# A change to a kernel

A Trainium2 kernel in Tile. Each change is traced through the code before it is run; then its result is given, and at the end why.

## The inputs

From the reference program:

~~~python
D_MODEL = 1024
BATCH = 1
SEQ = 512
DEPTH = 1
MEM_LEN = 256
EPS = 1e-6
NEG_INF = -1e30
BIG = 1e30
NSA_HEADS = 16
NSA_GROUPS = 4
NSA_HPG = NSA_HEADS // NSA_GROUPS
NSA_DH = 64
NSA_SCALE = NSA_DH ** -0.5
CMP_BLOCK = 32
CMP_STRIDE = 16
CMP_HIDDEN = 128
SEL_BLOCK = 64
SEL_TOPK = 16
N_LOCAL_FORCED = 2
WINDOW = 512
SEL_QBLOCK = 32
WIN_QBLOCK = 128
ML_HEADS = 4
ML_DH = 128
ML_CHUNK = 64
CONV_WIDTH = 4
MEM_HEADS = 4
MEM_DH = 128
MEM_SCALE = MEM_DH ** -0.5
D_FF = -(-8 * D_MODEL // (3 * 256)) * 256
N_BRANCH = 3
NSA_Q = NSA_HEADS * NSA_DH
NSA_KV = NSA_GROUPS * NSA_DH
ML_W = ML_HEADS * ML_DH
MEM_W = MEM_HEADS * MEM_DH
IN_SPLITS = (NSA_Q, 6 * NSA_KV, 3 * NSA_HEADS, 3 * ML_W, 2 * ML_HEADS, ML_W, MEM_W, N_BRANCH * D_MODEL)
IN_WIDTH = NSA_Q + 6 * NSA_KV + 3 * NSA_HEADS + 3 * ML_W + 2 * ML_HEADS + ML_W + MEM_W + N_BRANCH * D_MODEL
DEPTH_2 = 2
N_MIXERS = 2
POOL_WINDOWS = (2, 4, 8, 16)
N_POOL_GROUPS = len(POOL_WINDOWS)
CONV_KERNEL = 31
LN_EPS = 1e-5
def setup_inputs(seed=0):
    out = dict(first_inputs(seed))
    for name, value in second_inputs(seed + 1).items():
        if name != "x":
            out[name + "_2"] = value
    return out
def setup_inputs(seed=0):
    import zlib
    import numpy as np
    out = dict(_drawn_inputs(seed))
    spreads = {}
    factors = {'cmp_pe_k': 64.0,
     'ml_conv_b': 16.502,
     'g_mem': 4.814,
     'pool_b_2': 5.307,
     'conv_b_pw1_2': 8.0,
     'conv_b_dw_2': 4.986,
     'conv_ln_g_2': 3.067,
     'conv_ln_b_2': 8.0,
     'conv_b_pw2_2': 5.831,
     'cmp_w1_k': 3.752,
     'cmp_w2_k': 3.827,
     'cmp_pe_v': 8.0,
     'ml_head_g': 7.723}
    for name, (base, spread) in spreads.items():
        noise = np.random.default_rng([zlib.crc32(name.encode()), seed]).standard_normal(out[name].shape)
        drawn = base * np.exp(spread * noise) if base else spread * noise
        out[name] = __import__('jax').numpy.asarray(drawn.astype(out[name].dtype))
    for name, factor in factors.items():
        out[name] = (out[name] * factor).astype(out[name].dtype)
    return out
~~~

## The kernel

This version passes the check below. Parts that the changes do not touch are left out, as marked.

~~~python
from contextlib import ExitStack
import concourse.bass as bass
import concourse.tile as tile
from concourse import mybir
from concourse._compat import with_exitstack
from concourse.masks import make_identity
F32 = mybir.dt.float32
F32R = mybir.dt.float32r
BF16 = mybir.dt.bfloat16
AF = mybir.ActivationFunctionType
OP = mybir.AluOpType
AX = mybir.AxisListType
# ... lines 13 to 15 left out
D = 1024
KD = 8
NF = 22
NEG = -1.0e30
EPS = 1e-6
# ... lines 21 to 40 left out
class Mix:
    def __init__(self, units, gen, n, drain=False):
        self.units, self.gen, self.n, self.drain = [u for u in units if u is not None], gen, n, drain
class Side:
    def __init__(self, gen, n=None):
        self.gen, self.n = gen, n
class Emit:
# ... lines 48 to 63 left out
    def _split(self, i):
# ... lines 65 to 73 left out
        fn = lambda: self.nc.vector.tensor_tensor(out=lo[:, 0:n], in0=r, in1=hi[:, 0:n].bitcast(F32), op=OP.subtract)
        if self.lag:
            self.lows.append([i, self.lag, fn])
# ... lines 77 to 82 left out
    def add(self, items):
        self.units = []
        for it in items:
            for u in it.units if isinstance(it, Mix) else [it]:
                self.units += u.units if isinstance(u, Group) else [u] if isinstance(u, WUnit) else []
        self.items = items
# ... lines 89 to 102 left out
    def defer(self, n, fn):
        self.deferred.append([n, fn])
# ... lines 105 to 121 left out
    def steps(self, units):
        for u in units:
            gens = []
            for i, v in enumerate(u.units if isinstance(u, Group) else [u]):
                self.advance(self.cur, 0 if i else self.SPLIT_AHEAD)
                self.low(self.cur)
                gens.append(v.use(*self.sp.pop(self.cur)))
# ... lines 129 to 139 left out
    def pull(gen, n):
        k = 0
        while n is None or k < n:
            try:
                next(gen)
# ... lines 145 to 147 left out
    def run(self):
        self.cur = 0
        for it in self.items:
            if isinstance(it, (WUnit, Group)):
                self.pull(self.steps([it]), None)
            elif isinstance(it, Mix):
                total = sum(u.kt for u in it.units)
                done = at = 0
                for _ in self.steps(it.units):
                    at += 1
                    want = at * it.n // total
                    self.pull(it.gen, want - done)
                    done = want
                if it.drain:
                    self.pull(it.gen, None)
            elif isinstance(it, Side):
                self.pull(it.gen, it.n)
            else:
                it()
        self.flush()
class Model:
    def __init__(self, ctx, tc, a, out):
        self.ctx, self.tc, self.nc, self.a, self.out = ctx, tc, tc.nc, a, out
        self.base = ctx.enter_context(tc.tile_pool(name="base", bufs=1))
        self.stage = ctx.enter_context(tc.tile_pool(name="stage", bufs=1))
        self.em = Emit(self.nc, self.stage)
        self.xh = [None] * KD
        self.xl = [None] * KD
        self.mqk, self.qm, self.qs, self.sg, self.so, self.sqk = {}, {}, {}, {}, {}, {}
        self.y = [None] * KD
        self.o = [None, None]
        self.ps_tn = None
    def vec(self, name, i=0):
        o = VOFF[name] + i
        return self.vecs[:, o:o + 1]
    def mm(self, out, lhsT, rhs, start, stop):
        self.nc.tensor.matmul(out, lhsT, rhs, start=start, stop=stop)
    def mm3(self, out, a_hi, a_lo, b_hi, b_lo, start, stop):
        self.mm(out, a_hi, b_hi, start, False)
        self.mm(out, a_hi, b_lo, False, False)
        self.mm(out, a_lo, b_hi, False, stop)
    def proj(self, out, hi, lo, xh, xl, k0=0, start=True, stop=True):
        kt = hi.shape[1]
        for k in range(kt):
            self.mm3(out, hi[:, k, :], lo[:, k, :], xh[k0 + k], xl[k0 + k],
                     start and k == 0, stop and k == kt - 1)
            yield
    def split(self, hi, lo, src, scale=None):
        nc = self.nc
        if scale is None:
            nc.scalar.copy(hi, src)
            nc.vector.tensor_tensor(out=lo, in0=src, in1=hi.bitcast(F32), op=OP.subtract)
        else:
            nc.scalar.activation(out=hi, in_=src, func=AF.Copy if isinstance(scale, float) else AF.Identity,
                                 scale=scale)
            nc.vector.scalar_tensor_tensor(out=lo, in0=src, scalar=scale, in1=hi.bitcast(F32),
                                           op0=OP.mult, op1=OP.subtract)
    def xslot(self, k):
        self.xh[k] = self.base.tile([P, S], F32R, tag=f"xh{k}", name=f"xh{k}")
        self.xl[k] = self.base.tile([P, S], F32R, tag=f"xl{k}", name=f"xl{k}")
        return self.xh[k], self.xl[k]
    def sq_acc(self, src, m):
        nc = self.nc
        if m == 0:
            self.acc = [self.np.tile([P, S], F32, tag="acc", name="acc", bufs=2), None]
            nc.scalar.activation(out=self.acc[0], in_=src, func=AF.Square)
        else:
            t = self.np.tile([P, S], F32, tag="sq", name="sq", bufs=2)
            nc.scalar.activation(out=t, in_=src, func=AF.Square)
            if m < KD - 1:
# ... lines 218 to 228 stand in the diff
                                  bias=self.eps_t if eps == EPS else self.lneps_t)
        self.newton(R[:, 0:n], y, ps, dim * eps, 1.0 / dim)
    def rstd(self, acc, n=S, eps=EPS, dim=D, out=None, ps=None):
        acc = acc if isinstance(acc, list) else [acc]
        ps = self.pmm.tile([P, S], F32, tag="mm", name="ps_n") if ps is None else ps
        for i, t in enumerate(acc):
            self.mm(ps[:, 0:n], self.ones, t, i == 0, i == len(acc) - 1)
        R = out if out is not None else self.np.tile([P, S], F32, tag="R", name="R", bufs=2)
        self.rsqrt(R, ps[:, 0:n], n, dim, eps)
        return R
    def norm_tile(self, m, x, g, gi, acc=True):
        hi, lo = self.xslot(m)
        self.split(hi, lo, x, self.vec(g, gi))
        if acc:
            self.sq_acc(x, m)
    def set_R(self):
        nc = self.nc
        nc.vector.tensor_tensor(out=self.acc[0], in0=self.acc[0], in1=self.acc[1], op=OP.add)
        self.R = self.rstd(self.acc[0])
    def tok_sums(self, ps, c, srcs, first=True, last=True):
        for j, t in enumerate(srcs):
            for i in range(4):
                self.mm(ps[:, c + i:c + i + 1], t[:, i * P:(i + 1) * P], self.ones[:, 0:1], first and j == i == 0,
                        last and j == len(srcs) - 1 and i == 3)
    def tok_rsqrt(self, v, eps, dim):
        y = self.np.tile([P, 4], F32, tag="ty", name="ty", bufs=2)
        R = self.np.tile([P, 4], F32, tag="tR", name="tR", bufs=2)
        self.nc.scalar.activation(out=y, in_=v, func=AF.Abs_reciprocal_sqrt, scale=1.0 / dim,
                                  bias=self.eps_t if eps == EPS else self.lneps_t)
        self.newton(R, y, v, dim * eps, 1.0 / dim)
        return R
    def tok_start(self, pool=None):
        self.ps_tn = pool.tile([P, S], F32, tag="sc", name="ps_tn") if pool else \
            self.pmm.tile([P, S], F32, tag="mm", name="ps_tn")
        self.tok_sums(self.ps_tn, 0, [self.acc[0]], last=False)
        t = self.np.tile([P, 4], F32, tag="ty", name="warm", bufs=2)
        self.nc.scalar.activation(out=t[:, 0:1], in_=self.eps_t, func=AF.Abs_reciprocal_sqrt)
    def tok_rstd(self):
        if self.ps_tn is None:
            self.tok_start()
        self.tok_sums(self.ps_tn, 0, self.acc[1:], first=False)
        R = self.tok_rsqrt(self.ps_tn[:, 0:4], EPS, D)
        self.ps_tn = None
        return R
    def spread(self, R):
        ps = self.pmm.tile([P, S], F32, tag="mm", name="ps_r")
        for i in range(4):
            self.mm(ps[:, i * P:(i + 1) * P], R[:, i:i + 1].to_broadcast([P, P]), self.ident, True, True)
        return ps
    def ffn_items(self, win, wdn, evict, r_at, at=None):
        nc = self.nc
        st, late = {}, []
        hh, hl = [None] * NF, [None] * NF
        def f_units(f):
            def gate(hi, lo):
                ps = self.pmm.tile([P, S], F32, tag="mm", name="ps_g")
                yield from self.proj(ps, hi, lo, self.xh, self.xl)
                st["g", f] = ps
            def up(hi, lo):
                ps = self.pmm.tile([P, S], F32, tag="mm", name="ps_u")
                yield from self.proj(ps, hi, lo, self.xh, self.xl)
                if "R" in st:
                    act(ps)
                else:
                    late.append(lambda: act(ps))
            def act(ps):
                t = self.fp.tile([P, S], F32, tag="ft", name="ft", bufs=2)
                nc.vector.tensor_tensor(out=t, in0=st.pop(("g", f)), in1=self.R, op=OP.mult)
# ... lines 297 to 299 left out
                nc.vector.tensor_tensor(out=u, in0=ps, in1=self.R, op=OP.mult)
# ... lines 301 to 306 left out
        def d_units(half):
            items = []
            f0 = half * 11
            for mp in range(4):
                for kp, (k0, k1) in enumerate(((0, 6), (6, 11))):
                    for m in (2 * mp, 2 * mp + 1):
# ... lines 313 to 319 left out
                        items.append(WUnit(wdn[half, m][:, k0 * P:k1 * P], k1 - k0, P, use))
            return items
        def norm():
            self.set_R()
            st["R"] = self.R
# ... lines 325 to 327 left out
        items = [lambda: self.em.defer(r_at, norm), Group(us[0:3])] + us[3:4] + ([at] if at else []) + us[4:]
# ... lines 329 to 344 left out
    def post_norm(self, y, g, g_next, pools=()):
        nc = self.nc
        R = self.tok_rstd()
        for fn in pools:
            fn()
        R = self.spread(R)
        t = [None] * KD
        for m in range(KD + 1):
            if m < KD:
                t[m] = self.fp.tile([P, S], F32, tag="ft", name="ft", bufs=2)
                nc.vector.scalar_tensor_tensor(out=t[m], in0=y[m], scalar=self.vec(g, m), in1=R,
# ... lines 356 to 362 left out
        self.em.defer(9, self.squares)
# ... lines 364 to 366 left out
    def out_items(self):
        y = [None] * KD
        items = []
        for m in range(KD):
            def use(hi, lo, m=m):
                pool, tag = (self.psc, "sc") if m < 3 else (self.pmm, "mm")
                ps = pool.tile([P, S], F32, tag=tag, name="ps_o")
                if m == KD - 1:
                    self.em.defer(4, lambda: self.tok_start(self.psc))
# ... lines 376 to 379 left out
            items.append(WUnit(self.a["wo"][m], KD, P, use))
        return [Group(items[0:3])] + items[3:] + [lambda: self.post_norm(y, "g_post_mix", "g_pre_ffn", self.psum8)]
    def ffn1(self):
        nc = self.nc
        y = [None] * KD
        def evict(half, m, ps):
# ... lines 386 to 388 left out
            else:
                nc.vector.tensor_tensor(out=y[m], in0=y[m], in1=ps, op=OP.add)
                self.sq_acc(y[m], m)
                if m == KD - 2:
                    self.em.defer(2, self.tok_start)
        items = self.ffn_items(self.a["f1in"], self.a["f1dn"], evict, 40)
        return items + [lambda: self.post_norm(y, "g_post_ffn", "norm_g")]
    def pool_items(self, g_next, gi_next):
        nc, a = self.nc, self.a
        st, zp, zt = {}, {}, {}
        def z_unit(g):
            def use(hi, lo):
                zp[g] = [self.pmm.tile([P, 2, 256], F32, tag="mm", name="ps_z") for _ in range(2)]
# ... lines 402 to 408 left out
        def prep():
            st["R"] = self.tok_rstd()
# ... lines 411 to 419 left out
        def z_evict(g):
            for b in range(2):
# ... lines 422 to 424 left out
                for t in range(2):
                    nc.scalar.activation(out=zh[:, t, :], in_=zp[g][b][:, t, :], func=AF.Identity,
                                         scale=st["R"][:, 2 * b + t:2 * b + t + 1])
                for t in range(2):
                    nc.vector.scalar_tensor_tensor(out=zl[:, t, :], in0=zp[g][b][:, t, :],
                                                   scalar=st["R"][:, 2 * b + t:2 * b + t + 1],
                                                   in1=zh[:, t, :].bitcast(F32), op0=OP.mult, op1=OP.subtract)
        def window(g):
# ... lines 433 to 456 left out
            for m in ms:
                nc.vector.scalar_tensor_tensor(out=self.x[m], in0=ps[m], scalar=st["sc"][:, m:m + 1], in1=self.x[m],
                                               op0=OP.mult, op1=OP.add)
                hi, _ = self.xslot(m)
# ... lines 461 to 471 left out
        return [u[0], u[1], prep, u[2], ev(0), ev(1), u[3], bi(0, 1), wn(0), ev(2), bi(2, 3), wn(1), ev(3), bi(4, 5), wn(2), bi(6, 7), wn(3),
                lambda: self.em.defer(9, self.squares)]
    def load_band(self):
        self.band = []
        for g in range(4):
# ... lines 477 to 480 left out
            self.band.append((bw, bn))
    def wide(self, tag, dt):
        return self.fp.tile([P, 544], dt, tag=tag, name=tag, bufs=13)
    def conv_items(self, g_next, gi_next):
# ... lines 485 to 491 left out
        def g_use(hi, lo, m):
# ... lines 493 to 495 left out
            nc.vector.tensor_tensor(out=t, in0=ps, in1=self.R, op=OP.mult)
# ... lines 497 to 499 left out
            nc.vector.tensor_tensor(out=u, in0=st["a"], in1=self.R, op=OP.mult)
# ... lines 501 to 509 left out
        def taps(m, n_pe):
# ... lines 511 to 520 left out
            for i in range(n_pe):
                kk = 31 - n_pe + i
                while len(diag) < AHEAD and order:
# ... lines 524 to 528 left out
                    diag.append((gh, gl))
# ... lines 530 to 556 left out
        def all_taps():
            for _ in range(LAG):
                yield
            for m in range(KD):
                for i, _ in enumerate(taps(m, NPE[m])):
# ... lines 562 to 603 left out
        items = [prep]
# ... lines 605 to 607 left out
        gen = all_taps()
        for m in range(KD):
            pair = [WUnit(a["pw1"][2 * m], KD, P, a_use),
                    WUnit(a["pw1"][2 * m + 1], KD, P, lambda hi, lo, m=m: g_use(hi, lo, m))]
            if m == 0:
                items += [lambda: self.em.defer(12, self.set_R), Group(pair)]
            else:
                items.append(Mix(pair, gen, 15))
        items.append(Side(gen))
        items.append(ln)
        pw2 = []
        for m in range(KD):
            def use(hi, lo, m=m):
                ps = self.pmm.tile([P, S], F32, tag="mm", name="ps_c")
                yield from self.proj(ps, hi, lo, [st["h", k] for k in range(KD)], [st["l", k] for k in range(KD)])
                self.em.defer(1, lambda: done(ps, m)) if m < KD - 1 else done(ps, m)
            pw2.append(WUnit(a["pw2"][m], KD, P, use))
        return items + [Group(pw2[0:3])] + pw2[3:]
    def final_tile(self, m):
# ... lines 627 to 633 left out
        def turn():
# ... lines 635 to 644 left out
        if m < KD - 1:
            self.em.defer(4, turn)
        else:
            self.turn = turn
        if m == KD - 2:
            self.em.defer(5, self.tok_start)
    def final_items(self):
        nc = self.nc
        def fin():
            self.em.flush()
            R = self.tok_rstd()
            self.turn()
            for i in range(4):
                r = R[:, i:i + 1]
                for hf in range(2):
                    o = self.o[hf][i]
                    n = S - hf * P
                    if i % 2:
                        nc.scalar.activation(out=o[:, 0:n], in_=o[:, 0:n], func=AF.Identity, scale=r)
                    else:
                        nc.vector.tensor_scalar(out=o[:, 0:n], in0=o[:, 0:n], scalar1=r, scalar2=None, op0=OP.mult)
                    if hf:
                        nc.vector.tensor_scalar(out=o[:, n:], in0=self.last[:, i, :], scalar1=r, scalar2=None,
                                                op0=OP.mult)
                    nc.sync.dma_start(out=self.out[i * P:(i + 1) * P, hf * S:(hf + 1) * S], in_=o)
        return [fin]
    def mem_load(self):
        nc, a = self.nc, self.a
        self.mt = self.t0.tile([P, KD, 256], F32, name="memraw")
        for hf in range(2):
            nc.sync.dma_start(out=self.mt[:, 4 * hf:4 * hf + 4, :],
                              in_=a["memT"][hf * 512:(hf + 1) * 512, :].rearrange("(k p) n -> p k n", p=P))
    def mem_prep(self):
        nc, mt = self.nc, self.mt
        self.mh = [None] * KD
        self.ml = [None] * KD
        sq = [None] * 4
        for k in range(KD):
            self.mh[k] = self.t0.tile([P, 256], F32R, tag=f"mh{k}", name="mh")
            self.ml[k] = self.t0.tile([P, 256], F32R, tag=f"ml{k}", name="ml")
            self.split(self.mh[k], self.ml[k], mt[:, k, :], self.vec("g_mem", k))
            if k % 2:
                i = k // 2
                sq[i] = self.mp.tile([P, 2, 256], F32, tag=f"a{4 + i}", name="msq")
                nc.scalar.activation(out=sq[i], in_=mt[:, 2 * i:2 * i + 2, :], func=AF.Square)
                if i:
                    nc.vector.tensor_tensor(out=sq[0], in0=sq[0], in1=sq[i], op=OP.add)
        self.msq = sq[0]
    def mem_norm(self):
        self.Rm = self.t0.tile([P, 256], F32, name="Rm")
        self.rstd([self.msq[:, i, :] for i in range(2)], n=256, out=self.Rm,
                  ps=self.ppv.tile([P, S], F32, tag="pv", name="ps_n"))
    def mem_alloc(self):
        self.mk_h = self.mkp.tile([P, 4, 256], F32R, name="mk_h")
        self.mk_l = self.mkp.tile([P, 4, 256], F32R, name="mk_l")
        self.mv_h = self.mkp.tile([P, 2, S], F32R, name="mv_h")
        self.mv_l = self.mkp.tile([P, 2, S], F32R, name="mv_l")
    def mem_units(self):
        nc, a = self.nc, self.a
        items = []
        for h in range(8):
            def use(hi, lo, h=h):
                ps = (self.pmm.tile([P, S], F32, tag="mm", name="ps_mk") if h % 5 < 2 else
                      self.psc.tile([P, S], F32, tag="sc", name="ps_mk"))
                yield from self.proj(ps[:, 0:256], hi, lo, self.mh, self.ml)
                self.em.defer(2, lambda: evict(ps, h))
            def evict(ps, h):
                t = self.t0.tile([P, 256], F32, tag="mt", name="mt", bufs=3)
                nc.vector.tensor_tensor(out=t, in0=ps[:, 0:256], in1=self.Rm, op=OP.mult)
                if h < 4:
                    self.em.defer(2, lambda: self.split(self.mk_h[:, h, :], self.mk_l[:, h, :], t))
                    return
                def turn(c=h - 4):
                    pt = self.ptr.tile([P, S], F32, tag="tr", name="ps_mv")
                    pv = pt[:, 0:256].rearrange("p (t n) -> p t n", t=2)
                    for i in range(2):
# ... lines 721 to 727 stand in the diff
        for m in ms:
            t = self.mp.tile([P, S], F32, tag=f"y{m}", name="x0")
            self.nc.sync.dma_start(out=t, in_=self.a["xT"][m * P:(m + 1) * P, :])
            self.x0[m] = t
    def x_prep(self):
        nc, mp = self.nc, self.mp
        acc = mp.tile([P, S], F32, tag="a0", name="xsq")
        xg = [mp.tile([P, 4, S], F32, tag=t, name="xg") for t in ("bh", "bl")]
        for m in range(KD):
            self.xh[m] = xg[m // 4][:, m % 4, :]
            nc.scalar.activation(out=self.xh[m], in_=self.x0[m], func=AF.Identity, scale=self.vec("g_pre_mix", m))
            t = acc if m == 0 else mp.tile([P, S], F32, tag=f"a{1 + m % 3}", name="xsq")
            nc.scalar.activation(out=t, in_=self.x0[m], func=AF.Square)
            if m:
                nc.vector.tensor_tensor(out=acc, in0=acc, in1=t, op=OP.add)
        self.xsq = acc
    def x_norm(self):
        self.R = self.rstd(self.xsq, ps=self.ppv.tile([P, S], F32, tag="pv", name="ps_n"))
    def x_scale(self):
        nc = self.nc
        t = [None] * KD
        for m in range(KD + 2):
            if m < KD:
                t[m] = self.t0.tile([P, S], F32, tag="xn", name="xn", bufs=3)
                nc.vector.scalar_tensor_tensor(out=t[m], in0=self.x0[m], scalar=self.vec("g_pre_mix", m), in1=self.R,
                                               op0=OP.mult, op1=OP.mult)
            if 0 < m <= KD:
                hi, lo = self.xslot(m - 1)
                nc.scalar.copy(hi, t[m - 1])
            if m > 1:
                nc.vector.tensor_tensor(out=self.xl[m - 2], in0=t[m - 2], in1=self.xh[m - 2].bitcast(F32),
                                        op=OP.subtract)
            yield
    def feat(self, idx, evict):
        def use(hi, lo):
            ps = self.pmm.tile([P, S], F32, tag="mm", name="ps_z")
            yield from self.proj(ps, hi, lo, self.xh, self.xl)
            self.em.defer(2, lambda: evict(ps))
        return WUnit(self.a["wz"][idx], KD, P, use)
    def tok(self, idx, evict, pool, src=None, raw=False):
        nc = self.nc
        def use(hi, lo):
            ps = self.pmm.tile([P, S], F32, tag="mm", name="ps_t")
            if raw:
                for k in range(KD):
                    self.mm(ps, hi[:, k, :], self.xh[k], k == 0, k == KD - 1)
                    yield
            else:
                yield from self.proj(ps, hi, lo, self.xh, self.xl)
            z = getattr(self, pool).tile([P, S], F32, tag="tok", name="tok", bufs=1)
            if raw:
                nc.vector.tensor_tensor(out=z, in0=ps, in1=self.R, op=OP.mult)
            else:
                nc.scalar.copy(z, ps)
            def turn():
                pt = self.ptr.tile([P, 4, P], F32, tag="tr", name="ps_tt")
                for i in range(4):
                    nc.tensor.transpose(pt[:, i, :], z[:, i * P:(i + 1) * P], self.ident)
                evict(pt)
            self.em.defer(3, turn)
        return WUnit(self.a["wz"][idx] if src is None else src, KD, P, use, raw)
    def gates_evict(self, pv):
        nc, mp = self.nc, self.mp
        self.gsig = mp.tile([P, 4, 48], F32, name="gsig")
        nc.scalar.activation(out=self.gsig, in_=pv[:, :, 0:48], func=AF.Tanh, scale=0.5)
        nc.vector.tensor_scalar(out=self.gsig, in0=self.gsig, scalar1=0.5, scalar2=0.5, op0=OP.mult, op1=OP.add)
        self.gf = self.mkp.tile([P, 4, 8], F32, name="gf")
        nc.vector.tensor_tensor(out=self.gf, in0=pv[:, :, 48:56],
                                in1=self.gateb.unsqueeze(1).to_broadcast([P, 4, 8]), op=OP.add)
    def gates_log(self):
        nc, t0 = self.nc, self.t0
        sm = lambda nm: t0.tile([P, 4, 4], F32, name=nm, tag=nm)
        f_ = self.gf[:, :, 4:8]
# ... lines 801 to 826 left out
    def gates_side(self):
        nc, t1 = self.nc, self.t1
        i_, lf = self.gf[:, :, 0:4], self.lf
# ... lines 830 to 914 left out
    def ml_qk_evict(self, ps, h, which):
# ... lines 916 to 926 left out
        def act():
            nc.scalar.activation(out=zp[:, 3:], in_=t, func=AF.Tanh, scale=0.5)
            nc.vector.scalar_tensor_tensor(out=t, in0=zp[:, 3:], scalar=1.0, in1=t, op0=OP.add, op1=OP.mult)
            self.em.defer(2, halves)
# ... lines 931 to 935 left out
        self.em.defer(4, act)
# ... lines 937 to 944 left out
    def ml_head(self, h):
# ... lines 946 to 958 left out
                nc.scalar.activation(out=dt_[j][:, ts], in_=(dm if t == j else da)[:, ts], func=AF.Exp,
                                     bias=self.gv0[:, j, h:h + 1] if t == j else self.wb[j, t][:, h:h + 1])
        yield
        qh, ql = self.mqk[h, "q"]
        kh, kl = self.mqk[h, "k"]
        sqh, sql = [], []
        def halves(j):
            cs = slice(j * P, S)
            a_ = self.mp.tile([P, S], F32R, tag=f"y{4 + j}", name="sqh")
            b_ = t1.tile([P, S - j * P], F32R, tag=f"sql{j}", name="sql")
            self.split(a_[:, cs], b_, dt_[j][:, cs])
            sqh.append(a_)
            sql.append(b_)
        for j in range(4):
            cs = slice(j * P, S)
            pss = self.ptr.tile([P, S], F32, tag="tr", name="ps_s")
            self.mm3(pss[:, cs], kh[:, j * P:(j + 1) * P], kl[:, j * P:(j + 1) * P], qh[:, cs], ql[:, cs], True, True)
            nc.vector.tensor_tensor(out=dt_[j][:, cs], in0=pss[:, cs], in1=dt_[j][:, cs], op=OP.mult)
            if j:
                halves(j - 1)
            yield
        halves(3)
        ex = t1.tile([P, S], F32, tag="mex", name="mex", bufs=2)
        pe = self.psc.tile([P, S], F32, tag="sc", name="ps_nm")
        self.mm(pe, sel[64:112], rows[64:112], True, True)
        nc.scalar.activation(out=ex, in_=pe, func=AF.Exp)
        self.sqk[h] = (sqh, sql, ex)
        yield
    def ml_head_b(self, h):
        nc, t1 = self.nc, self.t1
        sqh, sql, ex = self.sqk.pop(h)
        num = self.ppv.tile([P, S], F32, tag="pv", name="ps_num")
        den = self.psc.tile([P, S], F32, tag="sc", name="ps_den")
        hs = slice(h * P, (h + 1) * P)
        for j in range(4):
            cs = slice(j * P, S)
            self.mm3(num[:, cs], self.vh[:, j, hs], self.vl[:, j, hs], sqh[j][:, cs], sql[j], j == 0, j == 3)
            self.mm(den[:, cs], self.ones_r, sqh[j][:, cs], j == 0, False)
            self.mm(den[:, cs], self.ones_r, sql[j], False, j == 3)
        dn = t1.tile([P, S], F32, tag="mdn", name="mdn", bufs=1)
        nc.vector.tensor_tensor(out=dn, in0=den, in1=ex, op=OP.max)
        nc.vector.scalar_tensor_tensor(out=dn, in0=den, scalar=-1.0, in1=dn, op0=OP.mult, op1=OP.max)
        sq = t1.tile([P, S], F32, tag="msqn", name="msqn", bufs=1)
        nc.vector.tensor_scalar(out=dn, in0=dn, scalar1=1.0e18, scalar2=None, op0=OP.min)
        nc.scalar.activation(out=sq, in_=num, func=AF.Square)
        nc.scalar.activation(out=ex, in_=dn, func=AF.Square, scale=float(EPS ** 0.5))
        yield
        pq = self.psc.tile([P, S], F32, tag="sc", name="ps_ms")
        self.mm(pq, self.ones, sq, True, True)
        v = self.mp.tile([P, S], F32, tag=f"a{h}", name="mv")
        ng = self.mp.tile([P, S], F32, tag=f"a{4 + h}", name="mng")
        nc.vector.scalar_tensor_tensor(out=ng, in0=self.so[h], scalar=1.0, in1=num, op0=OP.add, op1=OP.mult)
        nc.vector.scalar_tensor_tensor(out=v, in0=pq, scalar=1.0 / P, in1=ex, op0=OP.mult, op1=OP.add)
        self.nv[h] = (v, ng)
        yield
    def ml_final(self, hs):
        nc, t1 = self.nc, self.t1
        y = {}
        for h in hs:
            y[h] = t1.tile([P, S], F32, tag="zc", name="mfy", bufs=2) if h < 2 else \
                self.mp.tile([P, S], F32, tag=f"y{4 + h}", name="mfy")
            nc.scalar.activation(out=y[h], in_=self.nv[h][0], func=AF.Abs_reciprocal_sqrt)
        yield
        for h in hs:
# ... lines 1023 to 1031 stand in the diff
            yield
    def cmp_evict(self, ps, kv, pr):
        nc = self.nc
        t = self.cmpA[kv]
        g0, g1 = 2 * pr, 2 * pr + 1
        z = self.t2.tile([P, S], F32, tag="cz", name="cz", bufs=1)
        nc.vector.tensor_copy(z, ps)
        nc.scalar.copy(t[0:64, g0, :], ps[0:64, :])
        nc.scalar.copy(t[64:128, g1, 0:S - 1], ps[64:128, 1:S])
        nc.gpsimd.dma_start(out=t[64:128, g0, 0:S - 1], in_=z[0:64, 1:S])
        nc.gpsimd.dma_start(out=t[0:64, g1, :], in_=z[64:128, :])
    def cmp_side(self):
        nc, a, t2 = self.nc, self.a, self.t2
        for kv in "kv":
            w1, w2 = self.w1[kv]
            ph = self.psc.tile([P, S], F32, tag="sc", name="ps_h")
            o = VOFF["pe_" + kv]
            pb = self.psc.tile([P, S], F32, tag="sc", name="ps_pb")
            for p in range(16):
                self.mm(pb[:, 0:1], w1[p // 8][:, p % 8, :], self.vecs[:, o + p:o + p + 1], p == 0, p == 15)
            bias = t2.tile([P, 1], F32, tag="cb", name="cbias", bufs=2)
            nc.vector.tensor_copy(bias, pb[:, 0:1])
            yield
            for p in range(16):
                self.mm(ph[:, 0:124].rearrange("p (g n) -> p g n", g=4), w1[p // 8][:, p % 8, :],
                        self.cmpA[kv][:, :, 2 * p:2 * p + 481:16], p == 0, p == 15)
                if p % 8 == 7:
                    yield
            if kv == "k":
                self.cmp_load("v")
            hid = t2.tile([P, 4, 32], F32, tag="hid", name="hid", bufs=2)
            nc.vector.memset(hid[:, :, 31:32], 0.0)
            pre = t2.tile([P, 4, 31], F32, tag="hrep", name="hpre", bufs=1)
            h_ = hid[:, :, 0:31]
            nc.scalar.activation(out=pre, in_=ph[:, 0:124].rearrange("p (g n) -> p g n", g=4), func=AF.Identity,
                                 bias=bias)
            nc.scalar.activation(out=h_, in_=pre, func=AF.Tanh, scale=0.5)
            nc.vector.scalar_tensor_tensor(out=h_, in0=h_, scalar=1.0, in1=pre, op0=OP.add, op1=OP.mult)
            po = self.psc.tile([P, S], F32, tag="sc", name="ps_kc")
            if kv == "k":
                self.mm(po[:, 0:P], w2, hid.rearrange("p g n -> p (g n)"), True, True)
                pk = po[:, 0:P].rearrange("p (g n) -> p g n", g=4)
                self.split(self.kc_h, self.kc_l, pk, 0.5)
            else:
                rep = t2.tile([P, 4, 4, 32], F32, tag="hrep", name="hrep", bufs=1)
                nc.vector.tensor_copy(rep, hid.unsqueeze(2).to_broadcast([P, 4, 4, 32]))
                for g in range(4):
                    self.mm(po[:, g * P:(g + 1) * P], rep[:, g].rearrange("p j n -> p (j n)"), w2, True, True)
                self.split(self.vc[:, :, 0, :], self.vc[:, :, 1, :], po.rearrange("p (g n) -> p g n", g=4)[:, :, 0:64], 0.5)
            yield
    def qmem_evict(self, ps, h):
        hi = self.mkp.tile([P, S], F32R, tag="qmh", name="qmh", bufs=2)
        lo = self.mkp.tile([P, S], F32R, tag="qml", name="qml", bufs=2)
        self.split(hi, lo, ps)
        self.qm[h] = (hi, lo)
    def mem_pair(self, h0):
        nc, t2 = self.nc, self.t2
        sc = 128.0 ** -0.5
        pr, pt_ = {}, {}
        def score(h, hf):
            qh, ql = self.qm[h]
            ps = self.psc.tile([P, 2, 256], F32, tag="sc", name="ps_ms")
            for t in range(2):
                xs = slice((2 * hf + t) * P, (2 * hf + t + 1) * P)
                self.mm3(ps[:, t, :], qh[:, xs], ql[:, xs], self.mk_h[:, h, :], self.mk_l[:, h, :], True, True)
# ... lines 1097 to 1109 left out
        def turn(h, hf):
# ... lines 1111 to 1128 left out
        for step in (((score, h0, 0),), ((score, h0, 1),), ((score, h1, 0),), ((turn, h0, 0),),
                     ((turn, h0, 1), (score, h1, 1)), (), ((values, h0), (turn, h1, 0)), ((turn, h1, 1),), (),
# ... lines 1131 to 1160 left out
    def nsa_group(self, g):
# ... lines 1162 to 1239 left out
        def turn(n):
# ... lines 1241 to 1261 left out
        def pv(j, b, hf):
# ... lines 1263 to 1278 left out
            if b == 1 and hf == 1:
# ... lines 1280 to 1283 left out
                late.append((n + EV[0], lambda: nc.scalar.copy(y[r], o[64:128])))
                late.append((n + EV[1], lambda: nc.vector.tensor_tensor(out=y[r], in0=o[0:64], in1=y[r], op=OP.add)))
                late.append((n + EV[2], lambda: self.split(yh[t][r], yl[t][r], y[r])))
# ... lines 1287 to 1289 left out
        stages = ((score, 0), (turn, 4), (recip, 3), (rowmax, 1), (scale, 3), (evict, 5), (low, 5), (expo, 2))
# ... lines 1291 to 1310 left out
    def proj_unit(self, name, idx, m, hl, first, last=False):
        nc = self.nc
        def use(hi, lo):
            ps = self.pmm.tile([P, S], F32, tag="mm", name="ps_pj")
            yield from self.proj(ps, hi, lo, *hl())
            self.em.defer(2, lambda: done(ps))
        def done(ps):
# ... lines 1318 to 1324 left out
            if last:
                self.em.defer(3, lambda: self.split(*self.xslot(m), self.y[m], 0.5))
        return WUnit(self.a[name][idx], 4, P, use)
    def merge_items(self, b, name, hl, first, store, batch):
        items = []
# ... lines 1330 to 1334 left out
    def consts(self):
# ... lines 1336 to 1356 left out
        for t, sgn in ((self.mask_q, 1), (self.mask_s, -1)):
            nc.gpsimd.memset(t, 0.0)
            nc.gpsimd.affine_select(out=t, in_=t, pattern=[[-sgn, P]], compare_op=OP.is_ge, fill=NEG,
# ... lines 1360 to 1367 left out
    def mix_consts(self):
        nc, mp = self.nc, self.mp
        self.maskc = mp.tile([P, 4, 32], F32, name="maskc")
        nc.gpsimd.memset(self.maskc, 0.0)
        nc.gpsimd.affine_select(out=self.maskc, in_=self.maskc, pattern=[[P, 4], [-16, 32]], compare_op=OP.is_ge,
                                fill=NEG, base=-31, channel_multiplier=1)
        self.rowv = mp.tile([P, 1], F32, name="rowv")
        nc.gpsimd.affine_select(out=self.rowv, in_=self.ones[:, 0:1], pattern=[[0, 1]], compare_op=OP.is_ge, fill=0.0,
                                base=-31, channel_multiplier=1)
        self.kc_h = mp.tile([P, 4, 32], F32R, name="kc_h")
        self.kc_l = mp.tile([P, 4, 32], F32R, name="kc_l")
        self.vc = mp.tile([P, 4, 2, 64], F32R, name="vc")
    def mix_items(self):
        a, tc = self.a, self.tc
        pools = {}
        def opn(name, attr, **kw):
            def f():
                p = tc.tile_pool(name=name, **kw)
                setattr(self, attr, p.__enter__())
                pools[attr] = p
            return f
        def cls(attr):
            return lambda: pools.pop(attr).__exit__(None, None, None)
        def lazy(make):
            yield from make()
        def both():
            a, b = self.x_scale(), self.gates_log()
            while a or b:
                a = a if a and next(a, 0) is None else None
                if not a:
                    break
                yield
                for _ in range(3):
                    b = b if b and next(b, 0) is None else None
                    yield
            while b and next(b, 0) is None:
                yield
        lag = lambda n: lambda: setattr(self.em, "lag", n)
        items = [lag(3)]
        RX, RM, XS = 13, 4, 10
        def head():
            for at, n in (("ppv", 1), ("psc", 3), ("ptr", 2), ("pmm", 2)):
                opn(at, at, bufs=n, space=PSUM)()
            opn("mp", "mp", bufs=1)()
            opn("mkp", "mkp", bufs=1)()
            opn("t0", "t0", bufs=1)()
            self.np = self.em.early = self.t0
            self.x0 = [None] * KD
            self.x_load(range(0, 1))
            self.em.prefetch(1)
            self.x_load(range(1, 4))
            self.em.prefetch(2)
            self.x_load(range(4, KD))
            self.em.prefetch(3)
            self.mem_load()
            self.em.prefetch(5)
            self.mix_consts()
            self.mem_alloc()
            self.x_prep()
            self.mem_prep()
        mem = self.mem_units()
        vml = [self.tok(h, lambda pv, h=h: self.vml_evict(pv, h), "t0" if h < 2 else "t1") for h in range(4)]
        items += [head, lambda: self.em.defer(RX, self.x_norm),
                  Group([self.tok(None, self.gates_evict, "t0", src=a["wzg"], raw=True),
                         self.tok(0, lambda pv: self.vml_evict(pv, 0), "t0", raw=True)]), self.ml_consts,
                  lambda: self.em.defer(RM, self.mem_norm), Mix(mem, both(), XS + 27, True)] + vml[1:2]
        items += [self.em.flush, cls("t0"), opn("t1", "t1", bufs=1), self.ml_tri, lag(0)]
        qko = [[self.feat(4 + 3 * h, lambda ps, h=h: self.ml_qk_evict(ps, h, "q")),
                self.feat(5 + 3 * h, lambda ps, h=h: self.ml_qk_evict(ps, h, "k")),
                self.feat(6 + 3 * h, lambda ps, h=h: self.ml_o_evict(ps, h))] for h in range(4)]
        items += [Mix(vml[2:3] + qko[0], lazy(self.gates_side), 6, True)]
        qm = [self.feat(20 + h, lambda ps, h=h: self.qmem_evict(ps, h)) for h in range(4)]
        def head_gen(h):
# ... lines 1441 to 1452 stand in the diff
        def mem_gen(h0):
            if h0 == 0:
# ... lines 1455 to 1461 stand in the diff
        qkv = [[self.feat(26 + 4 * g, self.k_evict),
                self.feat(24 + 4 * g, lambda ps: self.q_evict(ps, 0)),
                self.feat(25 + 4 * g, lambda ps: self.q_evict(ps, 1)),
                self.tok(27 + 4 * g, self.v_evict, "t3")] for g in range(4)]
        items += qkv[0]
        mm_ = self.merge_items(2, "wpm", lambda: (self.bh, self.bl), False, self.t3_z, 1)
        gn = [self.sig_unit(0, m, self.t3_z) for m in range(KD)]
        p0 = [self.proj_unit("wpn", m, m, lambda: (self.ah, self.al), False) for m in range(KD)]
        p1 = [self.proj_unit("wpn", KD + m, m, lambda: (self.bh, self.bl), False, last=True) for m in range(KD)]
        zn = [u for m in range(KD) for u in (gn[m], p0[m])]
# ... lines 1472 to 1478 stand in the diff
                items.append(Side(gen))
        items += p1
        items += [self.em.flush, cls("t3"), cls("mp")]
        self.psum8 = [cls(n) for n in ("pmm", "ptr", "psc", "ppv")] + [self.open8]
        return [it for it in items if it is not None]
    def open8(self):
        self.pmm = self.ctx.enter_context(self.tc.tile_pool(name="pmm8", bufs=8, space=PSUM))
    def ml_consts(self):
        nc, mp = self.nc, self.mp
        self.vh = mp.tile([P, 4, S], F32R, name="bh")
        self.vl = mp.tile([P, 4, S], F32R, name="bl")
        self.bh = [self.vh[:, i, :] for i in range(4)]
        self.bl = [self.vl[:, i, :] for i in range(4)]
    def ml_tri(self):
        nc = self.nc
        self.nv, self.ah, self.al = {}, [None] * 4, [None] * 4
        self.hg = self.mkp.tile([P, 4], F32, name="hg")
        o = VOFF["ml_head_g"]
        nc.vector.tensor_scalar(out=self.hg, in0=self.vecs[:, o:o + 4], scalar1=0.5, scalar2=None, op0=OP.mult)
        self.tri_le = self.t1.tile([P, P], F32, name="tri_le")
        self.tri_gt = self.t1.tile([P, P], F32, name="tri_gt")
        nc.gpsimd.affine_select(out=self.tri_le, in_=self.ones, pattern=[[1, P]], compare_op=OP.is_ge, fill=0.0,
                                base=0, channel_multiplier=-1)
        nc.gpsimd.affine_select(out=self.tri_gt, in_=self.ones, pattern=[[-1, P]], compare_op=OP.is_ge, fill=0.0,
                                base=-1, channel_multiplier=1)
    def cmp_alloc(self):
        self.cmpA = {kv: self.t2.tile([P, 4, S], F32, name="cmpA" + kv) for kv in "kv"}
        self.w1 = {}
        self.cmp_load("k")
    def cmp_load(self, kv):
        nc, t2 = self.nc, self.t2
        w1 = [t2.tile([P, 8, P], F32, tag="w1", name="w1", bufs=2) for _ in range(2)]
        for i in range(2):
            nc.gpsimd.dma_start(out=w1[i], in_=self.a["w1" + kv].rearrange("p (k n) -> p k n", k=16)[:, 8 * i:8 * i + 8, :])
        w2 = t2.tile([P, P], F32, tag="w2", name="w2", bufs=2)
        nc.gpsimd.dma_start(out=w2, in_=self.a["w2" + kv])
        self.w1[kv] = (w1, w2)
    def t2_sg(self, m):
        return self.t2.tile([P, S], F32, tag="sg", name="sg", bufs=2)
    def t3_z(self, m):
        return self.t3.tile([P, S], F32, tag=f"z{m}", name="z")
    def build(self, part):
        tc, a = self.tc, self.a
        def later():
            self.fp = self.ctx.enter_context(tc.tile_pool(name="fp", bufs=1))
            self.np = self.fp
            self.x = [self.fp.tile([P, S], F32, tag=f"x{m}", name="x") for m in range(KD)]
            for m in range(KD):
                self.nc.scalar.dma_start(out=self.x[m], in_=a["xT"][m * P:(m + 1) * P, :])
        def dump(src):
            def f():
                for m in range(KD):
                    self.nc.sync.dma_start(out=self.out[m * P:(m + 1) * P, :], in_=src(m))
            return f
        items = []
        if part == "b2":
            items += [later, self.open8, lambda: [self.norm_tile(m, self.x[m], "norm_g", m) for m in range(KD)]]
        else:
            items = self.mix_items()
            if part == "y":
                items = items[:-2] + [dump(lambda m: self.y[m])] + items[-2:] + self.psum8
            else:
                items += [later] + self.out_items()
                if part == "mix":
# ... lines 1543 to 1555 left out
        self.em.add(items)
        self.em.run()
# ... lines 1558 to 1649 left out
~~~

## The check

Each version is built for the chip and then run in the instruction-level simulator with its race detector on. The run must end, and the outputs must be finite and agree with the reference within bounds. A version can fail by a data race, a semaphore race, a deadlock, NaN or inf, wrong values, a read of memory that it has not written, or a refusal by the build. The simulator fills memory that was never written with NaN and refuses most reads of bytes that still belong to an earlier tile. Tile gives a tile its slot at its first write; tiles of one tag take their slots in the order in which the code first writes them, while other ready work may be reordered; a deadlock over slots is found when the kernel is built.

## Change 1, to the kernel above

~~~diff
--- before.py
+++ after.py
@@ -218,11 +218,17 @@
                 nc.vector.tensor_tensor(out=self.acc[0], in0=self.acc[0], in1=t, op=OP.add)
             else:
                 self.acc[1] = t
-    def newton(self, R, y, v, add, mul):
+    def newton(self, *a):
+        for _ in self.newton_steps(*a):
+            pass
+    def newton_steps(self, R, y, v, add, mul):
         nc = self.nc
         nc.vector.scalar_tensor_tensor(out=R, in0=v, scalar=add, in1=y, op0=OP.add, op1=OP.mult)
+        yield
         nc.vector.scalar_tensor_tensor(out=R, in0=R, scalar=-0.5 * mul, in1=y, op0=OP.mult, op1=OP.mult)
+        yield
         nc.vector.scalar_tensor_tensor(out=R, in0=R, scalar=1.5, in1=y, op0=OP.add, op1=OP.mult)
+        yield
     def rsqrt(self, R, ps, n, dim, eps):
         y = self.np.tile([P, S], F32, tag="rs", name="ry", bufs=1)[:, 0:n]
         self.nc.scalar.activation(out=y, in_=ps, func=AF.Abs_reciprocal_sqrt, scale=1.0 / dim,
@@ -721,7 +727,7 @@
                         nc.tensor.transpose(pv[:, i, :], t[:, i * P:(i + 1) * P], self.ident)
                     cs = slice(c * P, (c + 1) * P)
                     self.split(self.mv_h[:, :, cs], self.mv_l[:, :, cs], pv)
-                self.em.defer(8, turn)
+                self.em.defer(10, turn)
             items.append(WUnit(a["wmkv"][h], KD, P, use))
         return items
     def x_load(self, ms):
@@ -1023,9 +1029,10 @@
             v, ng = self.nv.pop(h)
             R = t1.tile([P, S], F32, tag="mdn", name="mfr", bufs=1) if h < 2 else \
                 self.mp.tile([P, S], F32, tag="y5", name="mfr")
-            self.newton(R, y[h], v, 0.0, 1.0)
+            for _ in self.newton_steps(R, y[h], v, 0.0, 1.0):
+                yield
+            nc.vector.tensor_tensor(out=R, in0=R, in1=ng, op=OP.mult)
             yield
-            nc.vector.tensor_tensor(out=R, in0=R, in1=ng, op=OP.mult)
             self.ah[h] = self.mp.tile([P, S], F32R, tag=f"a{h}", name="a")
             self.al[h] = self.mp.tile([P, S], F32R, tag=f"a{4 + h}", name="a")
             self.split(self.ah[h], self.al[h], R, self.hg[:, h:h + 1])
@@ -1441,12 +1448,12 @@
             ga = self.ml_head(h) if h < 4 else iter(())
             gb = self.ml_head_b(h - 1) if h else iter(())
             gf = self.ml_final((0, 1)) if h == 4 else iter(())
-            for g in (gb, ga, ga, ga, gb, ga, ga, ga) if h < 4 else (gb, gf, gf, gb, gf, gf, gf, gb):
+            for g in (gb, ga, ga, ga, gb, ga, ga, ga) if h < 4 else (gb,) + (gf,) * 3 + (gb,) + (gf,) * 8 + (gb,):
                 next(g, None)
                 yield
-        fills = [qko[1], qko[2], qko[3], vml[3:] + qm[0:1], qm[1:2]]
+        fills = [qko[1], qko[2], qko[3], vml[3:], qm[0:2]]
         for h in range(5):
-            items.append(Mix(fills[h], lazy(lambda h=h: head_gen(h)), 8, True))
+            items.append(Mix(fills[h], lazy(lambda h=h: head_gen(h)), 8 if h < 4 else 13, True))
         items += [self.em.flush, cls("t1"), opn("t2", "t2", bufs=1), self.cmp_alloc]
         cu = [self.feat(16 + i, lambda ps, kv=kv, pr=pr: self.cmp_evict(ps, kv, pr))
               for i, (kv, pr) in enumerate((("k", 0), ("k", 1), ("v", 0), ("v", 1)))]
@@ -1455,7 +1462,7 @@
                 yield from self.ml_final((2, 3))
             yield from self.mem_pair(h0)
         mg = self.merge_items(1, "wpl", lambda: (self.ah, self.al), True, self.t2_sg, 2)
-        items += [Mix(cu, lazy(lambda: mem_gen(0)), 15, True)]
+        items += [Mix(cu, lazy(lambda: mem_gen(0)), 21, True)]
         items += [Mix(qm[2:] + mg[0:2], lazy(self.cmp_side), 10, True)]
         items += [Mix(mg[2:], lazy(lambda: mem_gen(2)), 10, True)]
         items += [self.em.flush, cls("t2"), cls("mkp"), opn("t3", "t3", bufs=1)]
@@ -1472,7 +1479,7 @@
         fill = [mm_[0:8], mm_[8:], zn[0:8], zn[8:]]
         for g in range(4):
             gen = lazy(lambda g=g: self.nsa_group(g))
-            items.append(Mix(fill[g], gen, 36))
+            items.append(Mix(fill[g], gen, 34))
             if g < 3:
                 items += [Mix(qkv[g + 1][0:2], gen, 7, True)] + qkv[g + 1][2:]
             else:
~~~

### Trace

1. Hunks in order.
- `newton` becomes a wrapper over `newton_steps`: the same three vector instructions on R, y, v, now with three yields.
- `mem_units`: the transposing `turn` is deferred 10 ticks instead of 8. It touches t0 tag `mt` (bufs=3), ptr tag `tr`, `mv_h` and `mv_l`.
- `ml_final`: the newton steps and the multiply by `ng` are spread over more yields. It touches tags `mdn`, `zc`, `y5`, `y{4+h}`, `a{h}`, `a{4+h}`.
- `head_gen`: for h == 4 the schedule is 14 entries instead of 8.
- `fills`: `qm[0]` moves from fill 3 to fill 4, and pull count 13 is used for h == 4.
- The Mix of `cu` goes from 15 to 21.
- The NSA Mix goes from 36 to 34.

2. `newton`. Does every caller still issue all three operations? `for _ in self.newton_steps(*a): pass` exhausts the generator, and positional arguments are used in `rsqrt`, `tok_rsqrt` and the old `ml_final`. Operands, dtypes and order are the same. The second and third operations read R as just written, and Tile supplies that same-engine wait. Closed by the loop.

3. `ml_final((0, 1))` counts. Pull 1 issues both activations. Head 0: pulls 2, 3, 4 are newton operations, pull 5 is R*ng, pull 6 is the split. Head 1: pulls 7, 8, 9, then 10 multiply, 11 split. `(gf,) * 3` plus `(gf,) * 8` gives 11, which is exact. The tuple has 1+3+1+8+1 = 14 entries. Mix pulls 13 and drain=True takes the rest.

4. Slots inside that interleave. `mdn` has bufs=1 in t1. `ml_head_b(3)` last uses `dn` in `nc.scalar.activation(out=ex, in_=dn, ...)`, before its first yield, in the first `gb`. R of head 0 is first written in gf pull 2, after it. R of head 1 is written in gf pull 7, and R of head 0 is last read in pull 6. `zc` has two slots for y[0] and y[1], both live to their third newton step. `a0` holds v, last read by newton step one, and `a4` holds ng, last read by the multiply. The new `ah`/`al` tiles are first written in the split afterwards. No cyclic wait appears here.

5. `ml_final((2, 3))` inside `mem_gen(0)` grows by 6 pulls, 5 to 11, and 15+6 = 21. It reads `nv[2]` and `nv[3]`. `nv[3]` is set in the second segment of `ml_head_b(3)`, drained earlier. `yield from` keeps `mem_pair` after it, and drain=True finishes both before `mg` reads `self.ah`.

6. `mem_units` turn. For h = 7 the evict fires 2 ticks after registration and the turn 10 after that. The following `vml[1:2]` has only 8 steps, so the turn is still pending, and `self.em.flush` runs it before `cls("t0")`. With 8 ticks too, 2+8 exceeded 8, so flush did it before. For `mt`, one tile comes per 8 ticks and lives about 10, so at most 2 are live against 3 slots. Closed by the flush.

7. `qm`. `qmh`/`qml` have bufs=2. `qm[0:2]` takes both, and `self.em.flush` after the loop issues the last evict before `mem_pair(0)`. `qm[2:]` is in a Mix after `mem_gen(0)` has drained, so the slots come back.

8. What left fill 3? `vml[3:] + qm[0:1]` had 16 steps; `vml[3:]` alone has 8. `tok.use` ends with the copy into z and `self.em.defer(3, turn)`, and `turn` transposes and calls `self.vml_evict(pv, 3)`. The consumer is `ml_head_b(3)`, reading `self.vh[:, j, hs]` and `self.vl[:, j, hs]` with hs = 384:512. It is `gb` of `head_gen(4)`, the very first pull. Does the turn precede it in program order?
Before: `turn` was registered after step 8 of 16, so it fired at about step 11 while `qm[0]` ran, well before `head_gen(4)`.

9. After, by hand. Fill 3: `at` = 1..8, n = 8, so one pull per step. `proj` yields eight times, once per k, and the copy and `defer` run on the ninth resume, after step 8's yield. The steps then end and the drain has no ticks. There is no flush between the Mix of h = 3 and that of h = 4; `self.em.flush` comes only after the loop.
Fill 4: 16 steps, n = 13. at = 1: 13//16 = 0. at = 2: 26//16 = 1, so `gb` runs to its first yield and issues all `num` matmuls. With one tick per step, the turn has counted 2 of 3. It fires at step 3, after those matmuls were traced.

10. The tick code (left-out lines after `gens.append`) is not printed. If a unit were finished and ticked before its eighth yield, the turn would fire at step 2, just ahead of the pull. The printed `proj` yields after its last matmul, which suggests the later registration. Any further defer inside the unprinted `vml_evict` would only make it later.

11. Consequence of the late turn. Tile tracks dependencies in the order traced, so a write traced after a read is a write-after-read, and the matmul does not wait for it. Columns 384:512 of `vh` then have no writer among the other heads' evictions, and the slot `bh` was last used by `xg` in `x_prep`, which is an earlier tile. Reading those bytes is a read of another tile's data.

12. Head 3's other inputs with the faster fill 3. `mqk[3, "k"]` is read on the second `ga` pull, now at = 3 instead of 6. The chain after the k unit is 2 + 4 + 2 = 8 ticks, and the o unit gives 8 steps before, so it is ready. Lines inside `ml_qk_evict` are partly left out.

13. NSA 36 to 34: two pulls move into the next Mix, which drains, or `Side(gen)` does. `nsa_group` is mostly left out; nothing printed breaks.

14. Weighing. The slot changes close. The one open order is `vml[3]`'s deferred turn against the first `gb` of `head_gen(4)`, which on the printed counts comes one step too early. The forecast is a read of `vh`/`vl` columns not yet written; the doubt is the unprinted tick code.

Verdict before the run: it reads memory that it has not written, or goes out of bounds (chance of passing: 35 in 100).

### Result

The version read memory that it had not written, or went out of bounds.

~~~text
RuntimeError: Attempt to read data for sbuf tensor bh_303 (id: 81) accessed memory that's potentially conflicting with
  - xg_186 (line 741, id: 42)
~~~

## Trying a fix

Step 9 found it, with step 11: `bh_303` is `self.vh`, read by `ml_head_b(3)` before `vml[3]`'s deferred `turn` was traced; `xg_186` (id 42; line 741) is the slot's earlier tile. The repair must issue that turn before `head_gen(4)`; a flush there depends on no tick count.

~~~diff
--- before.py
+++ after.py
@@ -1454,4 +1454,6 @@
         fills = [qko[1], qko[2], qko[3], vml[3:], qm[0:2]]
         for h in range(5):
+            if h == 4:
+                items.append(self.em.flush)
             items.append(Mix(fills[h], lazy(lambda h=h: head_gen(h)), 8 if h < 4 else 13, True))
         items += [self.em.flush, cls("t1"), opn("t2", "t2", bufs=1), self.cmp_alloc]
~~~

The flush stands between the Mix of h = 3 and that of h = 4, so columns 384:512 of `vh` and `vl` get their writes before the first `gb` reads them. The new schedule, `fills` and counts stay. The turn takes a `tr` slot after `ml_head(3)` has issued all its score tiles, so no waiting cycle is visible. What remains is any left-out defer inside `vml_evict`, which the flush likely drains too, or a hidden second fault. Chance of passing: 88 in 100.

The patched version passed the check.

The run confirms that issuing `vml[3]`'s turn before `head_gen(4)` removes the refused read; the patched version was not run on a chip. It cures the fault and keeps every hunk of the change, though none was tested alone. It gives up the turn's delay of three ticks: its transposes now stand before `qm[0]`'s matmuls. The forecast's view that the flush drains defers inside `vml_evict` was a guess at left-out lines.

## Why change 1 failed

The deciding rule, from the code and the message, is issue order: a read issued before the write that it needs does not wait for that write, so each column of `vh` and `vl` must be written in program order before `ml_head_b` reads it.

Before the change, `qm[0:1]` followed `vml[3]` in fill 3 and gave the turn eight more ticks.

A chip (not run) would multiply leftover `xg` bytes, giving wrong head 3 output.

The trace in hindsight. Right cause. Step 9 decided it, with step 8 naming the reader. The recount agrees with steps 3, 5 and 9: the 11 pulls of `ml_final`, the 14 entries, 15+6 = 21, and 26//16 = 1 at the second step of fill 4. Steps 9 and 10 rested on the left-out tick code, and step 10 on the unprinted `vml_evict`; the two runs settle that doubt in favour of a late evict. Steps 12 and 13 rested partly on left-out lines of `ml_qk_evict` and `nsa_group`. The patched version keeps both changes that they weigh, and its pass shows no fault there, in the simulator only.

To carry over. When a change moves filler units between interleaved work lists, count the ticks left after the last producer's deferred evict and compare them with the step at which the next list's first pull reads its result. Without a flush between them, the filler was what kept the write ahead of the read.
